# Transformer layers with several attention forms, expert mixtures and gated embeddings

A Trainium2 kernel in raw Bass, and a series of changes to it. Each change is traced through the code, then its result is given.

The kernel runs 256 tokens, as two tiles of 128 rows, through projections, four attention passes (`att_a`, `att_b`, `att_n`, `att_m`), a squared-ReLU feed-forward block, and two expert mixtures each followed by a gated embedding. SP streams weights from HBM into `ring`, four slots of 4096 columns, and refills a slot when the semaphore and count recorded in `freed` are reached. The Tensor engine accumulates in the eight PSUM banks of `bank`; the Scalar and Vector engines empty them, and the GpSimd engine stages attention operands and spreads expert weights. Every order between engines is an explicit semaphore count, with thresholds inside the `Fori` loops computed from the trip index.

## The kernel

This version passes the check below. Parts that the changes do not touch are left out, as marked.

~~~python
import math
import numpy as np
TOKENS, TILES, P = 256, 2, 128
D_MODEL, KB = 1024, 8
HEADS_A, DIM_A = 8, 64
Q_RANK, KV_RANK, NOPE, ROPE = 768, 256, 64, 32
DIM_B = NOPE + ROPE
IN_WIDTH = 3 * HEADS_A * DIM_A + Q_RANK + KV_RANK + ROPE
NSA_WIDTH = 1024 + 6 * 256 + 48
HEADS, KV_HEADS, DIM = 16, 4, 64
N_CMP, CMP_PAD = 15, 16
EXPERTS, GROUPS, PER_GROUP = 32, 4, 8
SPAN = 384
MASKED = -1e30
EPS = 1e-6
SLOTS, SLOT = 4, 4096
TABLE = {}
_at = 0
for _name, _width in (("ident", 128), ("dist", SPAN), ("causal", SPAN), ("cmp_bias", 512), ("cmp_valid", 128),
                      ("onehot", SPAN), ("log_count", SPAN), ("inv_freq", 16), ("neg_slope", 16),
                      ("rank4", 4), ("rank8", 8)):
    TABLE[_name] = (_at, _width)
    _at += _width
TABLE_WIDTH = _at
# ... lines 25 to 31 left out
    def put(name, value, rows=P):
        at, width = TABLE[name]
        t[:rows, at:at + width] = value.reshape(rows, width)
# ... lines 35 to 60 left out
def build_program(nc, a, out):
# ... lines 62 to 65 left out
    ALU, ACT, AX = mybir.AluOpType, mybir.ActivationFunctionType, mybir.AxisListType
    ds = bass.ds
    ctx = ExitStack()
    def sb(name, shape, dt=F32):
        return ctx.enter_context(nc.sbuf_tensor(name, shape, dt))
    def sem(name):
        return ctx.enter_context(nc.semaphore(name))
    bank = ctx.enter_context(nc.psum_tensor("bank", [P, 8, 512], F32))
# ... lines 74 to 79 left out
    mix = sb("mix", [P, TILES, D_MODEL])
    toep = sb("toep", [P, HEADS_A, SPAN])
    work = sb("work", [P, 3072])
    table = sb("table", [P, TABLE_WIDTH])
    stat = sb("stat", [P, 1400])
    zeros = sb("zeros", [P, 512])
    junk = sb("junk", [P, 768])
    eps = sb("eps", [P, 1])
    def const(name, n=P):
        at, width = TABLE[name]
        return table[0:n, at:at + width]
    ident = const("ident")
    proj = arena[:, 0:2 * 2624].rearrange("p (t n) -> p t n", t=TILES)
# ... lines 93 to 147 left out
    toep_dram = nc.dram_tensor("toep_dram", [HEADS_A * P * SPAN], F32).ap()
    cw_dram = nc.dram_tensor("cw_dram", [2, EXPERTS, TOKENS], F32).ap()
# ... lines 150 to 154 left out
    squares_summed, roots_taken, rows_scaled = sem("squares_summed"), sem("roots_taken"), sem("rows_scaled")
    turned, act_turned, dve_turned = sem("turned"), sem("act_turned"), sem("dve_turned")
    lin_made, act_took, dve_took = sem("lin_made"), sem("act_took"), sem("dve_took")
    squared, sums_ready, scale_ready = sem("squared"), sem("sums_ready"), sem("scale_ready")
    dve_step, pool_step, mix_step = sem("dve_step"), sem("pool_step"), sem("mix_step")
    bias_row_made, bias_row_ready = sem("bias_row_made"), sem("bias_row_ready")
    gains_scaled = sem("gains_scaled")
    pos_turned, pos_ready = sem("pos_turned"), sem("pos_ready")
    toep_spread, toep_ready = sem("toep_spread"), sem("toep_ready")
    angle_ready, sines_ready, latent_ready = sem("angle_ready"), sem("sines_ready"), sem("latent_ready")
    NAMES = ("staged", "front_turned", "act_front", "dve_front", "scores_made", "biased", "maxed", "probs_made",
             "probs_turned", "probT_ready", "values_made", "mixed")
    at_sem = {n: sem(n) for n in NAMES}
    (staged, front_turned, act_front, dve_front, scores_made, biased, maxed, probs_made, probs_turned, probT_ready,
     values_made, mixed) = (at_sem[n] for n in NAMES)
    c_scores, c_scored, c_shifted, c_exped, c_probs, c_turned, cT_ready, c_values, c_taken = (
        sem(n) for n in ("c_scores", "c_scored", "c_shifted", "c_exped", "c_probs", "c_turned", "cT_ready",
                         "c_values", "c_taken"))
    doubled, cmp_turned, blocks_made, cmp_hid_made, gelu_done = (
        sem(n) for n in ("doubled", "cmp_turned", "blocks_made", "cmp_hid_made", "gelu_done"))
# ... lines 175 to 187 left out
    def slot(n):
        return ring[:, n % SLOTS, :]
    def wait_landed(eng, n):
        eng.wait_ge(landed[n % SLOTS], 16 * (n // SLOTS + 1))
    lins = []
    took = {"act": 0, "dve": 0}
    def took_sem(engine):
        return act_took if engine == "act" else dve_took
    def linear(name, w, k, n_cols, operand, dest, kind, step=512):
        jobs = []
        for c0 in range(0, n_cols, step):
            width = min(step, n_cols - c0)
            n = len(chunks)
            src = w.rearrange("(p k) n -> p k n", k=k)[:, :, c0:c0 + width]
            view = slot(n)[:, 0:k * width].rearrange("p (k n) -> p k n", k=k)
            chunks.append((view, src))
            for s0 in range(0, width, 512):
                sw = min(512, width - s0)
                for t in range(TILES):
                    engine = "dve" if kind == "add" or (kind == "copy" and t == 1) else "act"
                    job = dict(m=len(lins), chunk=n, view=view[:, :, s0:s0 + sw], k=k, width=sw, t=t, operand=operand,
                               dest=dest[:, t, c0 + s0:c0 + s0 + sw], kind=kind, engine=engine, first=not jobs)
                    took[engine] += 1
                    job["took"] = took[engine]
                    lins.append(job)
                    jobs.append(job)
            freed.append((lin_made, len(lins)))
        return jobs
# ... lines 216 to 258 left out
    FF = 8
# ... lines 260 to 283 left out
    t_mix2 = turn(mix, KB, [(turned_x, None)])
    l_nsa_o = linear("nsa_o", a["a_w_out_2"][0], KB, D_MODEL, turned_x, h, "add")
    def expert_chunks(layer):
        first = len(chunks)
        for e in range(EXPERTS):
            chunks.append(("expert", layer, e))
            freed.append((down_made, layer * EXPERTS + e + 1))
        return first
    n_moe, t_moe, moe_first = [None, None], [None, None], [None, None]
    n_ple, t_ple, t_embed, l_embed, l_gate = ([None, None] for _ in range(5))
    def moe_and_ple(layer):
        n_moe[layer] = norm([(h, rows, D_MODEL)])
        t_moe[layer] = turn(rows, KB, [(turned_x, gains[f"ln_ffn{layer}"])])
        moe_first[layer] = expert_chunks(layer)
        t_embed[layer] = turn(embed[:, layer], 2, [(second_x[:, 0:2, :], None)])
        l_embed[layer] = linear("embed", a["ple_w_proj_2"][layer], 2, D_MODEL, second_x[:, 0:2, :], ple_y, "copy",
                                step=1024)
        n_ple[layer] = norm([(h, rows, D_MODEL)])
        t_ple[layer] = turn(rows, KB, [(turned_x, gains[f"ln_ple{layer}"])])
        l_gate[layer] = linear("gate", a["ple_w_gate_2"][layer], KB, D_MODEL, turned_x, ple_gate, "gate")
# ... lines 304 to 307 left out
    l_q = linear("q", a["b_w_q_2"][0], KB, D_MODEL, turned_x, moba_q, "copy")
    r_moba = root(40, DIM)
    t_mix3 = turn(mix, KB, [(turned_x, None)])
    l_moba_o = linear("moba_o", a["b_w_out_2"][0], KB, D_MODEL, turned_x, h, "add")
    moe_and_ple(1)
    assert stat_at[0] <= 1400
    attended = {n: 0 for n in NAMES}
    mix_steps = [0]
    def heads(view, n, d):
        return view.rearrange("p t (h d) -> p t h d", d=d)
    def scales(r, lo, n):
        return r["scale"].rearrange("p (t h) -> p t h", t=TILES)[:, :, lo:lo + n]
    def attention(times, dim, operands, cores, mix_at, mix_per_core):
        s = dict(times=times, dim=dim, operands=operands, cores=cores, mix_at=mix_at, base=dict(attended),
                 mix_base=mix_steps[0], mix_per=sum(mix_per_core), mix_before=[sum(mix_per_core[:i]) for i in
                                                                             range(len(mix_per_core))])
        n = len(cores)
        per = dict(staged=len(operands), front_turned=len(operands),
                   act_front=sum(o["engine"] == "act" for o in operands),
                   dve_front=sum(o["engine"] == "dve" for o in operands), mixed=n)
        for name in NAMES:
            attended[name] += per.get(name, 4 * n) * times
        s["per"] = per
        mix_steps[0] += s["mix_per"] * times
        return s
    def operand(src, scale, stage, dest, n, banks, gain, engine):
        return dict(src=src, scale=scale, stage=stage, dest=dest, n=n, banks=banks, gain=gain, engine=engine)
    qa = heads(proj[:, :, 0:512], 8, 64)
    ka = heads(proj[:, :, 512:1024], 8, 64)
    va = heads(proj[:, :, 1024:1536], 8, 64)
    att_a = attention(2, 64, [
        operand(qa, scales(r_a, 0, 8), staged_q[:, :, :, 0:64], qT, 4, (0, 1), head_gain[:, 0:1], "act"),
        operand(ka, scales(r_a, 8, 8), staged_k[:, :, :, 0:64], kT, 4, (2, 3), head_gain[:, 1:2], "dve"),
    ], [dict(kT=kT, shared=False, v=va, bias="toep", gate=None, add=False)], 0, [1])
    vb = heads(kvb, 8, 128)[:, :, :, 64:128]
    att_b = attention(2, DIM_B, [
        operand(heads(qb, 8, 96), scales(r_bq, 0, 8), staged_q, qT, 4, (0, 1), None, "act"),
        operand(heads(kb, 8, 96), scales(r_bk, 0, 8), staged_k, kT, 4, (2, 3), None, "dve"),
    ], [dict(kT=kT, shared=False, v=vb, bias="causal", gate=None, add=False)], 8, [1])
    nq = heads(proj[:, :, 0:1024], 16, 64)
    nks, nvs, nkw, nvw = (heads(proj[:, :, 1536 + 256 * i:1792 + 256 * i], 4, 64) for i in range(4))
    att_n = attention(4, 64, [
        operand(nq, scales(r_nsa, 0, 16), staged_q[:, :, :, 0:64], qT, 4, (0, 1), head_gain[:, 2:3], "act"),
        operand(nks, scales(r_nsa, 16, 4), staged_k[:, :, 0:1, 0:64], kT, 1, (2,), head_gain[:, 4:5], "dve"),
        operand(nkw, scales(r_nsa, 20, 4), staged_k2, kT2, 1, (3,), head_gain[:, 5:6], "act"),
    ], [dict(kT=kT, shared=True, v=nvs, bias="alibi", gate=1, add=True),
        dict(kT=kT2, shared=True, v=nvw, bias="alibi", gate=2, add=True)], 0, [3, 3])
    mq = heads(moba_q, 16, 64)
    mk = heads(moba_kv[:, :, 0:256], 4, 64)
    mv = heads(moba_kv[:, :, 256:512], 4, 64)
    att_m = attention(4, 64, [
        operand(mq, scales(r_moba, 0, 16), staged_q[:, :, :, 0:64], qT, 4, (0, 1), head_gain[:, 6:7], "act"),
        operand(mk, scales(r_moba, 16, 4), staged_k[:, :, 0:1, 0:64], kT, 1, (2,), head_gain[:, 7:8], "dve"),
    ], [dict(kT=kT, shared=True, v=mv, bias="alibi", gate=None, add=False)], 0, [1])
    small = []
    def load_small(dest, src):
        small.append((dest, src))
    load_small(table[:, :], a["table"])
    for name, src in (("norm_mix_g", a["norm_mix_g"]), ("norm_ffn_g", a["norm_ffn_g"]),
# ... lines 367 to 386 left out
        load_small(embed[:, i], a["p_2"][i, 0].rearrange("(t p) n -> p t n", p=P))
    load_small(rel[:, :], a["rel_bias"])
    load_small(pos_i[:, :], a["positions"][0].rearrange("(t p) -> p t", p=P))
    def wait_small(eng):
        eng.wait_ge(small_loaded, 16 * len(small))
    def act_norm(act, n):
        for i, (src, dest, width, r) in enumerate(n["parts"]):
            for t in range(TILES):
                nc.scalar.activation(dest[:, t, :], src[:, t, :], ACT.Square,
                                     accum_out=r["sum"][:, t:t + 1]).then_inc(squares_summed, 1)
            act.wait_ge(squares_summed, n["sums"] + TILES * (i + 1))
            act_root(act, r)
    def act_root(act, r):
        nc.scalar.activation(r["root"], r["sum"], ACT.Sqrt, scale=1.0 / r["dim"],
                             bias=eps[0:r["sum"].shape[0], 0:1]).then_inc(roots_taken, 1)
    dve_steps = [0]
    def dve_link(dve, ins):
        dve_steps[0] += 1
        ins.then_inc(dve_step, 1)
        dve.wait_ge(dve_step, dve_steps[0])
# ... lines 407 to 418 left out
    def dve_norm(dve, n):
        for i, (src, dest, _, r) in enumerate(n["parts"]):
            dve_root(dve, r)
            for t in range(TILES):
                nc.vector.tensor_scalar(dest[:, t, :], src[:, t, :], r["scale"][:, t:t + 1], None,
                                        ALU.mult).then_inc(rows_scaled, 1)
    def pe_turn(pe, jobs):
        for j in jobs:
            if j["m"] >= 4:
                before = turns[j["m"] - 4]
                pe.wait_ge(act_turned if before["engine"] == "act" else dve_turned, before["took"])
            b = 4 + j["m"] % 4
            for kk in range(2):
# ... lines 432 to 435 left out
    def take_turn(eng, jobs, engine):
        for j in jobs:
# ... lines 438 to 441 left out
            for dest, gain in j["dests"]:
# ... lines 443 to 446 left out
                for kk in range(2):
# ... lines 448 to 451 left out
                    else:
                        last = nc.vector.tensor_scalar(dest[:, k, :], src, gain[:, k:k + 1], None, ALU.mult)
            last.then_inc(act_turned if engine == "act" else dve_turned, 1)
    def wait_turned(eng, jobs):
        for engine, s in (("act", act_turned), ("dve", dve_turned)):
# ... lines 457 to 472 left out
    def take_linear(eng, jobs, engine):
        for j in jobs:
            if j["engine"] != engine:
                continue
            eng.wait_ge(lin_made, j["m"] + 1)
            src = bank[:, j["m"] % 4, 0:j["width"]]
            if j["kind"] == "add":
                nc.vector.tensor_tensor(j["dest"], j["dest"], src, ALU.add).then_inc(dve_took, 1)
            elif j["kind"] == "gate":
                nc.scalar.activation(j["dest"], src, ACT.Sigmoid).then_inc(act_took, 1)
            elif engine == "act":
                nc.scalar.copy(j["dest"], src).then_inc(act_took, 1)
            else:
                nc.vector.tensor_copy(j["dest"], src).then_inc(dve_took, 1)
    def wait_took(eng, jobs):
        for engine in ("act", "dve"):
            n = max((j["took"] for j in jobs if j["engine"] == engine), default=0)
            if n:
                eng.wait_ge(took_sem(engine), n)
    def pool_attention(pool, s):
        b, n_op = s["base"], len(s["operands"])
        with pool.Fori(0, s["times"]) as i:
            for o, x in enumerate(s["operands"]):
                pool.wait_ge(front_turned, b["front_turned"] + i * n_op)
                for t in range(TILES):
                    last = nc.gpsimd.tensor_tensor(
# ... lines 499 to 502 left out
    def pe_attention(pe, s, compressed=False):
        b, n_op, n_core, d = s["base"], len(s["operands"]), len(s["cores"]), s["dim"]
        with pe.Fori(0, s["times"]) as i:
            pe.wait_ge(biased, b["biased"] + i * (4 * n_core))
            for o, x in enumerate(s["operands"]):
                pe.wait_ge(staged, b["staged"] + i * n_op + (o + 1))
                for r in range(x["n"]):
                    for t in range(TILES):
                        to = bank[0:d, x["banks"][r // 2], (r % 2) * 256 + t * P:(r % 2) * 256 + (t + 1) * P]
                        if r == t == 0:
                            mm = nc.tensor.matmul(to, x["stage"][:, t, r, :], ident, start=True, stop=True)
                        else:
                            mm = nc.tensor.transpose(to, x["stage"][:, t, r, :], ident)
                mm.then_inc(front_turned, 1)
            pe.wait_ge(act_front, b["act_front"] + (i + 1) * s["per"]["act_front"])
            pe.wait_ge(dve_front, b["dve_front"] + (i + 1) * s["per"]["dve_front"])
            if compressed:
                pe_compressed(pe, i, b)
            for c, core in enumerate(s["cores"]):
                n0 = i * (4 * n_core) + 4 * c
                for r in range(4):
                    if c:
                        pe.wait_ge(biased, b["biased"] + n0 + (r - 3))
                    kr = 0 if core["shared"] else r
                    nc.tensor.matmul(bank[:, r, 0:P], qT[0:d, r, 0:P], core["kT"][0:d, kr, 0:P], start=True, stop=True)
                    nc.tensor.matmul(bank[:, r, P:SPAN], qT[0:d, r, P:2 * P], core["kT"][0:d, kr, :],
                                     start=True, stop=True).then_inc(scores_made, 1)
                def turn_probs(r):
                    pe.wait_ge(probs_made, b["probs_made"] + n0 + (r + 1))
# ... lines 532 to 537 left out
                def values(r):
                    pe.wait_ge(probT_ready, b["probT_ready"] + n0 + (r + 1))
                    if r == 0:
                        pe.wait_ge(mixed, b["mixed"] + i * n_core + c)
                    v = core["v"]
                    head = i if core["shared"] else i * 4 + r
# ... lines 544 to 553 left out
    def act_attention(act, s, compressed=False):
        b, n_core, d = s["base"], len(s["cores"]), s["dim"]
        mine = [(o, x) for o, x in enumerate(s["operands"]) if x["engine"] == "act"]
        with act.Fori(0, s["times"]) as i:
            act.wait_ge(scores_made, b["scores_made"] + i * (4 * n_core))
            for o, x in mine:
                take_front(act, x, i, s, o)
# ... lines 561 to 581 left out
    def take_front(eng, x, i, s, o):
        d, b = s["dim"], s["base"]
        eng.wait_ge(front_turned, b["front_turned"] + i * len(s["operands"]) + (o + 1))
        for n, bk in enumerate(x["banks"]):
            heads_here = min(2, x["n"] - 2 * n)
# ... lines 587 to 595 left out
            else:
                last = nc.vector.tensor_scalar(to, src, x["gain"], None, ALU.mult)
        last.then_inc(act_front if x["engine"] == "act" else dve_front, 1)
    def dve_attention(dve, s, compressed=False):
        b, n_core, d = s["base"], len(s["cores"]), s["dim"]
        with dve.Fori(0, s["times"]) as i:
            dve.wait_ge(scores_made, b["scores_made"] + i * (4 * n_core))
            for o, x in enumerate(s["operands"]):
                if x["engine"] == "dve":
# ... lines 605 to 607 left out
            for c, core in enumerate(s["cores"]):
                n0 = i * (4 * n_core) + 4 * c
                for r in range(4):
                    dve.wait_ge(scores_made, b["scores_made"] + n0 + (r + 1))
                    src = bank[:, r, 0:SPAN]
                    if core["bias"] == "toep":
# ... lines 614 to 618 left out
                    else:
                        ins = nc.vector.scalar_tensor_tensor(out=logit[:, r, :], in0=const("dist"),
                                                             scalar=const("neg_slope")[:, ds(i * 4 + r, 1)], in1=src,
                                                             op0=ALU.mult, op1=ALU.add)
                    ins.then_inc(biased, 1)
                    dve.wait_ge(biased, b["biased"] + n0 + (r + 1))
                    nc.vector.tensor_reduce(neg_max[:, r, 0:1], logit[:, r, 0:P], AX.X, ALU.max, negate=True)
                    nc.vector.tensor_reduce(neg_max[:, r, 1:2], logit[:, r, P:SPAN], AX.X, ALU.max,
                                            negate=True).then_inc(maxed, 1)
                step = s["mix_base"] + i * s["mix_per"] + s["mix_before"][c]
                dve.wait_ge(values_made, b["values_made"] + n0 + 4)
# ... lines 630 to 635 left out
                if core["gate"] is None:
                    nc.vector.tensor_tensor(here, values, shares, ALU.mult).then_inc(mixed, 1)
                else:
                    nc.vector.tensor_tensor(share4, share4, gates[:, :, ds(i * 4, 4), core["gate"]],
                                            ALU.mult).then_inc(mix_step, 1)
                    dve.wait_ge(mix_step, step + 2)
                    nc.vector.tensor_tensor(part[:, :, :].rearrange("p (t h) d -> p t h d", t=TILES), values, shares,
                                            ALU.mult).then_inc(mixed, 1)
                    dve.wait_ge(mixed, b["mixed"] + i * n_core + (c + 1))
                    nc.vector.tensor_tensor(here, here, part[:, :, :].rearrange("p (t h) d -> p t h d", t=TILES),
                                            ALU.add).then_inc(mix_step, 1)
                    dve.wait_ge(mix_step, step + 3)
    def pe_compressed(pe, i, b):
        pe.wait_ge(c_scored, i)
        for t in range(TILES):
            for r in range(4):
                at = (t * 4 + r) * CMP_PAD
                mm = nc.tensor.matmul(bank[:, 7, at:at + CMP_PAD], qT[0:64, r, t * P:(t + 1) * P],
                                      kcT[0:64, ds(i * CMP_PAD, CMP_PAD)], start=True, stop=True)
        mm.then_inc(c_scores, 1)
        pe.wait_ge(c_probs, i + 1)
        for j in range(8):
            mm = nc.tensor.transpose(bank[0:CMP_PAD, 4 + j // 4, (j % 4) * P:(j % 4 + 1) * P], cl[:, j, :], ident)
        mm.then_inc(c_turned, 1)
        pe.wait_ge(cT_ready, i + 1)
        pe.wait_ge(mixed, b["mixed"] + i * 2)
        for j in range(8):
            mm = nc.tensor.matmul(bank[:, 6, j * 64:(j + 1) * 64], cT[:, j, :], cmp_kv[:, 1, i, :], start=True,
                                  stop=True)
        mm.then_inc(c_values, 1)
        pe.wait_ge(c_taken, i + 1)
# ... lines 667 to 673 left out
    def dve_compressed(dve, i):
        n = [0]
        def link(ins):
            n[0] += 1
            ins.then_inc(c_steps, 1)
            dve.wait_ge(c_steps, i * 6 + n[0])
        dve.wait_ge(c_scores, i + 1)
        nc.vector.tensor_tensor(cl[:, :, :].rearrange("p j n -> p (j n)"), bank[:, 7, 0:128],
                                const("cmp_bias").rearrange("p (g n) -> p g n", g=4)[:, i, :],
                                ALU.add).then_inc(c_scored, 1)
        dve.wait_ge(c_scored, i + 1)
        link(nc.vector.tensor_reduce(share[:, :], cl[:, :, :], AX.X, ALU.max))
        nc.vector.tensor_tensor(cl[:, :, :], cl[:, :, :], share[:, :].unsqueeze(2).to_broadcast([P, 8, CMP_PAD]),
                                ALU.subtract).then_inc(c_shifted, 1)
        dve.wait_ge(c_exped, i + 1)
        nc.vector.tensor_tensor(cl[:, :, :].rearrange("p j n -> p (j n)"), cl[:, :, :].rearrange("p j n -> p (j n)"),
                                const("cmp_valid"), ALU.mult).then_inc(c_probs, 1)
# ... lines 691 to 707 left out
    def pe_ffn(pe):
        def up(c, n, value, hid_value):
            pe.wait_ge(landed[n % SLOTS], value)
            for half in range(2):
                b = 4 + 2 * (c % 2) + half
                if hid_value is not None:
                    pe.wait_ge(ff_relu_done, hid_value[half])
                for q in range(2):
                    f = 2 * half + q
                    for k in range(KB):
                        mm = nc.tensor.matmul(bank[:, b, q * 256:(q + 1) * 256],
                                              slot(n)[:, k * 512 + f * P:k * 512 + (f + 1) * P], turned_x[:, k, :],
                                              start=k == 0, stop=k == KB - 1)
                mm.then_inc(ff_up_made, 1)
        def down(c, n, value, hid_value):
            pe.wait_ge(landed[n % SLOTS], value)
            pe.wait_ge(ff_hid_ready, hid_value)
            for j in range(4):
                for t in range(TILES):
                    for half in range(2):
                        mm = nc.tensor.matmul(bank[:, 2 * t + half, :], ff_hid(c)[:, j, t * P:(t + 1) * P],
                                              slot(n)[:, j * 1024 + half * 512:j * 1024 + (half + 1) * 512],
                                              start=False, stop=False, skip_group_check=True)
            mm.then_inc(ff_down_made, 1)
        def at(n, i=0):
            return 16 * (n // SLOTS + 1) + i * 16
        f = ff_first
        up(0, f, at(f), None)
        with pe.Fori(0, 3) as i:
            for u in range(2):
                up(u + 1, f + 1 + 2 * u, at(f + 1 + 2 * u, i), (i * 4 + 1, i * 4 + 2) if u else (i * 4, i * 4))
                down(u, f + 2 + 2 * u, at(f + 2 + 2 * u, i), i * 4 + 2 * u + 2)
        up(7, f + 13, at(f + 13), (11, 12))
        down(6, f + 14, at(f + 14), 14)
        down(7, f + 15, at(f + 15), 16)
    def ff_hid(c):
        return work[:, (c % 2) * 1024:(c % 2 + 1) * 1024].rearrange("p (j n) -> p j n", j=4)
    def act_ffn(act):
        def relu(c, made, down_value):
            for half in range(2):
                act.wait_ge(ff_up_made, made + half + 1)
                if down_value is not None and half == 0:
                    act.wait_ge(ff_down_made, down_value)
                nc.scalar.activation(ff_hid(c)[:, 2 * half:2 * half + 2, :].rearrange("p j n -> p (j n)"),
                                     bank[:, 4 + 2 * (c % 2) + half, :], ACT.Relu).then_inc(ff_relu_done, 1)
        relu(0, 0, None)
        relu(1, 2, None)
        with act.Fori(0, 3) as i:
            for u in range(2):
                relu(u, i * 4 + (4 + 2 * u), i * 2 + (u + 1))
    def dve_ffn(dve):
        with dve.Fori(0, FF // 2) as i:
            for c in range(2):
                for half in range(2):
                    dve.wait_ge(ff_relu_done, i * 4 + (2 * c + half + 1))
                    x = ff_hid(c)[:, 2 * half:2 * half + 2, :].rearrange("p j n -> p (j n)")
                    nc.vector.tensor_tensor(x, x, x, ALU.mult).then_inc(ff_hid_ready, 1)
        add_banks(dve, ff_down_made, FF, ff_added)
    def add_banks(dve, s, value, signal):
        dve.wait_ge(s, value)
        for t in range(TILES):
            for half in range(2):
                cols = h[:, t, half * 512:(half + 1) * 512]
                nc.vector.tensor_tensor(cols, cols, bank[:, 2 * t + half, :], ALU.add).then_inc(signal, 1)
    def expert(slot_n):
        s = slot(slot_n)
# ... lines 774 to 779 left out
    def sp_experts(sp, layer):
        first = moe_first[layer]
        views = expert_views(layer)
        def load(u, e, before):
            s, n = (first + u) % SLOTS, first + u
            sp.wait_ge(*before)
            sp.dma_start(ring[:, s, 0:1024], views[0][:, e, :]).then_inc(landed[s], 16)
            sp.dma_start(ring[:, s, 1024:2048], views[1][:, e, :]).then_inc(up_landed[s], 16)
            sp.dma_start(ring[:, s, 2048:3072], views[2][:, e, :]).then_inc(down_landed[s], 16)
        for u in range(SLOTS):
            load(u, u, freed[first + u - SLOTS])
        with sp.Fori(0, EXPERTS // SLOTS - 1) as i:
            for u in range(SLOTS):
                load(u, i * SLOTS + (SLOTS + u), (down_made, layer * EXPERTS + u + 1 + i * SLOTS))
    def pe_experts(pe, layer):
        first, e0 = moe_first[layer], layer * EXPERTS
        def gate_up(u, i):
            n = first + u
            s = n % SLOTS
            gate, up, _ = expert(n)
            b = 4 + u % 2
            pe.wait_ge(landed[s], 16 * (n // SLOTS + 1) + i * 16)
            if not (isinstance(i, int) and i == 0 and u < 2):
                pe.wait_ge(hid_scaled, e0 + u - 1 + i * SLOTS)
            for k in range(KB):
                nc.tensor.matmul(bank[:, b, 0:256], gate[:, k, :], turned_x[:, k, :], start=k == 0, stop=k == KB - 1)
            pe.wait_ge(up_landed[s], 16 * (8 * layer + u // SLOTS + 1) + i * 16)
            for k in range(KB):
                mm = nc.tensor.matmul(bank[:, b, 256:512], up[:, k, :], turned_x[:, k, :], start=k == 0,
                                      stop=k == KB - 1)
            mm.then_inc(gateup_made, 1)
        def down(u, i):
            n = first + u
            s = n % SLOTS
            w = expert(n)[2]
            pe.wait_ge(down_landed[s], 16 * (8 * layer + u // SLOTS + 1) + i * 16)
            pe.wait_ge(hid_ready, e0 + u + 1 + i * SLOTS)
            for t in range(TILES):
                for half in range(2):
                    mm = nc.tensor.matmul(bank[:, 2 * t + half, :], moe_hid(u)[:, t * P:(t + 1) * P],
                                          w[:, half * 512:(half + 1) * 512], start=False, stop=False,
                                          skip_group_check=True)
            mm.then_inc(down_made, 1)
        gate_up(0, 0)
        gate_up(1, 0)
        down(0, 0)
        with pe.Fori(0, EXPERTS // SLOTS - 1) as i:
            for u in range(SLOTS):
                gate_up(u + 2, i)
                down(u + 1, i)
        last = EXPERTS - SLOTS
        for u in range(2, SLOTS):
            gate_up(last + u, 0)
            down(last + u - 1, 0)
        down(last + 3, 0)
    def moe_hid(u):
        return work[:, (u % 2) * 256:(u % 2 + 1) * 256]
    def silu_rows(u):
        return work[:, 512 + (u % 2) * 256:512 + (u % 2 + 1) * 256]
    def act_experts(act, layer):
        e0 = layer * EXPERTS
        with act.Fori(0, EXPERTS // 2) as i:
            for u in range(2):
                act.wait_ge(gateup_made, e0 + u + 1 + i * 2)
                nc.scalar.activation(silu_rows(u), bank[:, 4 + u, 0:256], ACT.Silu).then_inc(silu_done, 1)
    def dve_experts(dve, layer):
        e0 = layer * EXPERTS
        with dve.Fori(0, EXPERTS // SLOTS) as i:
            dve.wait_ge(cw_spread, 16 * (8 * layer + 1) + i * 16)
            for u in range(SLOTS):
                dve.wait_ge(silu_done, e0 + u + 1 + i * SLOTS)
                nc.vector.tensor_tensor(silu_rows(u), silu_rows(u), bank[:, 4 + u % 2, 256:512],
                                        ALU.mult).then_inc(hid_scaled, 1)
                dve.wait_ge(hid_scaled, e0 + u + 1 + i * SLOTS)
                if layer or u >= 2:
                    dve.wait_ge(down_made, e0 + u - 1 + i * SLOTS)
                elif u == 1:
                    dve.wait_ge(down_made, i * SLOTS)
                else:
                    dve.wait_ge(down_made, i * SLOTS)
                nc.vector.tensor_tensor(moe_hid(u), silu_rows(u), token_weight[:, i * SLOTS + u, :],
                                        ALU.mult).then_inc(hid_ready, 1)
        add_banks(dve, down_made, e0 + EXPERTS, moe_added)
    def pool_spread(pool, layer):
        pool.wait_ge(cwT_ready, layer + 1)
        pool.dma_start(cw_dram[layer], cwT[:, :]).then_inc(cw_stored, 16)
        pool.wait_ge(cw_stored, 16 * (layer + 1))
        src = cw_dram[layer].rearrange("e n -> (e n)")
        with pool.Fori(0, EXPERTS // SLOTS) as i:
            pool.dma_start(arena[:, ds(i * (SLOTS * TOKENS), SLOTS * TOKENS)],
                           src[ds(i * (SLOTS * TOKENS), SLOTS * TOKENS)].partition_broadcast(P)).then_inc(cw_spread, 16)
            pool.wait_ge(cw_spread, 16 * (8 * layer + 1) + i * 16)
# ... lines 872 to 887 left out
    def dve_route(dve, layer):
        v = nc.vector
        def link(ins):
            dve_link(dve, ins)
        def c1(at):
            return rt[:, :, at]
        def wide(x, n):
            return x.unsqueeze(2).to_broadcast([P, TILES, n])
# ... lines 896 to 940 left out
    def pe_moe_and_ple(pe, layer):
# ... lines 942 to 948 left out
        wait_turned(pe, t_embed[layer])
        pe.wait_ge(moe_added, 4 * (layer + 1))
        pe_linear(pe, l_embed[layer])
        pe.wait_ge(rows_scaled, n_ple[layer]["scaled"] + 2)
# ... lines 953 to 967 left out
    def dve_moe_and_ple(dve, layer):
# ... lines 969 to 972 left out
        take_turn(dve, t_embed[layer], "dve")
        dve.wait_ge(moe_added, 4 * (layer + 1))
        dve_norm(dve, n_ple[layer])
        take_linear(dve, l_embed[layer], "dve")
# ... lines 977 to 986 left out
    def sp_chunk(sp, n):
        if n >= SLOTS:
            sp.wait_ge(*freed[n - SLOTS])
        view, src = chunks[n]
        sp.dma_start(view, src).then_inc(landed[n % SLOTS], 16)
    @block.sync
    def _(sp):
        for t in range(TILES):
            sp.dma_start(h[:, t, :], a["x"][0, t * P:(t + 1) * P, :]).then_inc(x_loaded, 16)
        for n in range(moe_first[0]):
            sp_chunk(sp, n)
        sp_experts(sp, 0)
        for n in range(moe_first[0] + EXPERTS, moe_first[1]):
            sp_chunk(sp, n)
        sp_experts(sp, 1)
        for n in range(moe_first[1] + EXPERTS, len(chunks)):
            sp_chunk(sp, n)
        sp.wait_ge(ple_done, 4)
        for t in range(TILES):
            sp.dma_start(out[0, t * P:(t + 1) * P, :], h[:, t, :]).then_inc(stored, 16)
        sp.wait_ge(stored, 32)
    @block.gpsimd
    def _(pool):
        steps = [0]
        def link(ins):
            steps[0] += 1
            ins.then_inc(pool_step, 1)
            pool.wait_ge(pool_step, steps[0])
        g = nc.gpsimd
        g.memset(zeros[:, :], 0.0)
        g.memset(eps[:, :], EPS).then_inc(cleared, 1)
        for dest, src in small:
            pool.dma_start(dest, src, allow_slow_non_contiguous=True).then_inc(small_loaded, 16)
        pool.wait_ge(bias_row_ready, 1)
        pool.dma_start(toep_dram.rearrange("(h p n) -> h p n", h=HEADS_A, p=P),
                       bias_row[:, :].unsqueeze(1).to_broadcast([HEADS_A, P, SPAN])).then_inc(toep_spread, 16)
        pool.wait_ge(toep_spread, 16)
        pool.dma_start(toep[:, :, P:SPAN], bass.AP(toep_dram.tensor, 127, [[SPAN - 1, P], [P * SPAN, HEADS_A], [1, 256]])
                       ).then_inc(toep_ready, 16)
        pool.dma_start(toep[:, :, 0:P], bass.AP(toep_dram.tensor, 255, [[SPAN - 1, P], [P * SPAN, HEADS_A], [1, P]])
                       ).then_inc(toep_ready, 16)
        wait_took(pool, l_ukv)
        pool.wait_ge(squared, 4)
        pool.wait_ge(sines_ready, 2)
        wait_small(pool)
        q4, k4, kv4 = heads(qb, 8, 96), heads(kb, 8, 96), heads(kvb, 8, 128)
        sine, cosine = rope[:, 6], rope[:, 7]
        for t in range(TILES):
            g.tensor_tensor(k4[:, t, :, 0:NOPE], kv4[:, t, :, 0:NOPE],
                            gain_bk[:, 0:NOPE].unsqueeze(1).to_broadcast([P, 8, NOPE]), ALU.mult)
            g.tensor_tensor(rope_k[:, t, :], proj[:, t, 2560:2592], gain_bk[:, NOPE:DIM_B], ALU.mult)
            link(g.tensor_tensor(q4[:, t], q4[:, t], gain_bq[:, :].unsqueeze(1).to_broadcast([P, 8, DIM_B]), ALU.mult))
            for x1, x2, n in ((q4[:, t, :, NOPE:NOPE + 16], q4[:, t, :, NOPE + 16:DIM_B], 8),
                              (rope_k[:, t, 0:16].unsqueeze(1), rope_k[:, t, 16:32].unsqueeze(1), 1)):
                cos = cosine[:, t].unsqueeze(1).to_broadcast([P, n, 16])
                sin = sine[:, t].unsqueeze(1).to_broadcast([P, n, 16])
                tmp = rope_tmp[:, :, 0:n, :]
                g.tensor_tensor(tmp[:, 0], x1, cos, ALU.mult)
                g.tensor_tensor(tmp[:, 1], x2, sin, ALU.mult)
                g.tensor_tensor(tmp[:, 2], x2, cos, ALU.mult)
                link(g.tensor_tensor(tmp[:, 3], x1, sin, ALU.mult))
                g.tensor_tensor(x1, tmp[:, 0], tmp[:, 1], ALU.subtract)
                link(g.tensor_tensor(x2, tmp[:, 2], tmp[:, 3], ALU.add))
            link(g.tensor_copy(k4[:, t, :, NOPE:DIM_B], rope_k[:, t].unsqueeze(1).to_broadcast([P, 8, ROPE])))
        pool.wait_ge(scale_ready, 1)
        pool_attention(pool, att_a)
        pool.wait_ge(scale_ready, 3)
        pool_attention(pool, att_b)
        wait_took(pool, l_nsa)
        g.memset(blocks, 0.0).then_inc(blocks_cleared, 1)
        for i in range(2):
            for t in range(TILES):
                src = proj[:, t, 1024 + 256 * i:1280 + 256 * i].rearrange("p (g d) -> p g d", d=64)
                last = g.tensor_copy(rows[:, i, t * 512:(t + 1) * 512].rearrange("p (g x d) -> p g x d", g=4, x=2),
                                     src.unsqueeze(2).to_broadcast([P, 4, 2, 64]))
            last.then_inc(doubled, 1)
        pool.wait_ge(scale_ready, 4)
        pool_attention(pool, att_n)
        pool_spread(pool, 0)
        pool.wait_ge(scale_ready, 5)
        pool_attention(pool, att_m)
        pool_spread(pool, 1)
    @block.tensor
    def _(pe):
        pe.wait_ge(cleared, 1)
        wait_small(pe)
        nc.tensor.matmul(bank[0:HEADS_A, 0, 0:SPAN], rel[:, :], const("onehot", 32), start=True,
                         stop=True).then_inc(bias_row_made, 1)
        for i in range(2):
            mm = nc.tensor.transpose(bank[:, 1, i * 16:(i + 1) * 16], pos_rows[:, i, :], ident[0:16, 0:16])
        mm.then_inc(pos_turned, 1)
# ... lines 1078 to 1091 left out
        pe_attention(pe, att_b)
        pe.wait_ge(mixed, att_n["base"]["mixed"])
        pe_turn(pe, t_mix1)
        wait_turned(pe, t_mix1)
# ... lines 1096 to 1150 left out
        pe_attention(pe, att_m)
        pe.wait_ge(mixed, attended["mixed"])
        pe_turn(pe, t_mix3)
        wait_turned(pe, t_mix3)
        pe_linear(pe, l_moba_o)
        pe_moe_and_ple(pe, 1)
    @block.scalar
    def _(act):
        def squares(dest, src, last=False):
            ins = nc.scalar.activation(dest, src, ACT.Square)
            if last:
                ins.then_inc(squared, 1)
        act.wait_ge(cleared, 1)
        act.wait_ge(x_loaded, 32)
        act_norm(act, n_mix)
        act.wait_ge(angle_ready, 1)
        nc.scalar.activation(rope[:, 6], rope[:, 4], ACT.Sin).then_inc(sines_ready, 1)
        nc.scalar.activation(rope[:, 7], rope[:, 5], ACT.Sin).then_inc(sines_ready, 1)
        wait_small(act)
        act.wait_ge(gains_scaled, 2)
        take_turn(act, t_mix, "act")
        take_linear(act, l_in, "act")
        wait_took(act, l_in)
        act_norm(act, n_lat)
        work_a = work[:, 0:2048].rearrange("p (t n) -> p t n", t=TILES)
        for t in range(TILES):
# ... lines 1177 to 1238 left out
        act_moe_and_ple(act, 1)
    @block.vector
    def _(dve):
        v = nc.vector
        def link(ins):
            dve_link(dve, ins)
        dve.wait_ge(x_loaded, 32)
        dve_norm(dve, n_mix)
        wait_small(dve)
        dve.wait_ge(bias_row_made, 1)
        v.tensor_tensor(bias_row[:, :], bank[0:HEADS_A, 0, 0:SPAN], const("log_count", HEADS_A),
                        ALU.add).then_inc(bias_row_ready, 1)
        dve.wait_ge(pos_turned, 1)
        v.tensor_copy(cmp_pos[:, :, :].rearrange("p i j -> p (i j)"), bank[:, 1, 0:32]).then_inc(pos_ready, 1)
        for col in (2, 6):
            v.tensor_scalar(head_gain[:, col:col + 1], head_gain[:, col:col + 1], DIM ** -0.5, None,
                            ALU.mult).then_inc(gains_scaled, 1)
        link(v.tensor_copy(posf[:, :], pos_i[:, :]))
        for t in range(TILES):
            last = v.tensor_scalar(rope[:, 0, t], const("inv_freq"), posf[:, t:t + 1], None, ALU.mult)
        link(last)
        magic = 12582912.0
        p1 = 6.28125
# ... lines 1262 to 1339 left out
        dve.wait_ge(kc_turned, 1)
        v.tensor_scalar(kcT[:, :], bank[0:64, 4, 0:64], head_gain[:, 3:4], None, ALU.mult).then_inc(kcT_ready, 1)
        dve.wait_ge(gates_ready, 1)
        dve_attention(dve, att_n, compressed=True)
# ... lines 1344 to 1363 left out
INPUTS = (
# ... lines 1365 to 1371 left out
def kernel(**inputs):
# ... lines 1373 to 1379 left out
    for name, value in given.items():
        arrays[f"in_{name}"] = value
        aps[name] = nc.dram_tensor(f"in_{name}", value.shape, mybir.dt.from_np(value.dtype),
                                   kind="ExternalInput").ap()
    out = nc.dram_tensor("out_0", (1, TOKENS, D_MODEL), mybir.dt.float32, kind="ExternalOutput").ap()
# ... lines 1385 to 1388 left out
~~~

## The check

Each version is built for the chip and then run in the instruction-level simulator with its race detector on. The run must end, and the outputs must be finite and agree with the reference within bounds. A version can fail by a data race (a PSUM bank conflict among them), a semaphore race, a deadlock, NaN or inf, wrong values, a read of memory that it has not written, or a refusal by the build. The simulator fills memory that was never written with NaN and refuses most reads of bytes that still belong to an earlier tile.

## Change 1, to the kernel above

~~~diff
--- before.py
+++ after.py
@@ -1167,7 +1167,6 @@
         nc.scalar.activation(rope[:, 6], rope[:, 4], ACT.Sin).then_inc(sines_ready, 1)
         nc.scalar.activation(rope[:, 7], rope[:, 5], ACT.Sin).then_inc(sines_ready, 1)
         wait_small(act)
-        act.wait_ge(gains_scaled, 2)
         take_turn(act, t_mix, "act")
         take_linear(act, l_in, "act")
         wait_took(act, l_in)
~~~

The change removes the Scalar engine's wait on `gains_scaled` ahead of `take_turn` for `t_mix`, leaving the Vector engine's two scalings of `head_gain` and their increments in place. Two things are to be checked: whether the scaling of `head_gain` columns 2 and 6 is ordered before `take_front` reads them, and whether `l_in` writes banks 0 and 1 only after `bias_row` and `cmp_pos` are taken from them.

Vector scales `head_gain` columns 2 and 6 in `for col in (2, 6):`, and no `dve_attention` call is printed ahead of that loop. Vector's queue is strict FIFO, so every `biased` increment follows both scalings. PE waits for `b["biased"]` before it turns an operand: 16 for `att_n` (8 each from `att_a` and `att_b`) and 48 for `att_m`. `take_front` then waits on `front_turned`, so both columns are final when they are read.

Vector takes `bias_row` from bank 0 and `cmp_pos` from bank 1 ahead of those scalings. On Scalar, `act.wait_ge(angle_ready, 1)` and two `ACT.Sin` activations stand before the removed line. Their angles start from `rope[:, 0, t]`, made from `posf`, which Vector writes after both bank copies and both scalings; no Vector line printed before that signals `angle_ready`. Scalar therefore already stands behind both copies when it starts `take_turn(act, t_mix, "act")`. Every order that the removed wait handed on through that turn to `l_in` is still given.

Verdict: it passes the check.

Result: the version passed the check.

## Change 2, to the kernel above

~~~diff
--- before.py
+++ after.py
@@ -165,6 +165,8 @@
     NAMES = ("staged", "front_turned", "act_front", "dve_front", "scores_made", "biased", "maxed", "probs_made",
              "probs_turned", "probT_ready", "values_made", "mixed")
     at_sem = {n: sem(n) for n in NAMES}
+    OPENED = ("front_turned", "scores_made", "biased", "mixed")
+    OPEN = 2
     (staged, front_turned, act_front, dve_front, scores_made, biased, maxed, probs_made, probs_turned, probT_ready,
      values_made, mixed) = (at_sem[n] for n in NAMES)
     c_scores, c_scored, c_shifted, c_exped, c_probs, c_turned, cT_ready, c_values, c_taken = (
@@ -311,7 +313,7 @@
     l_moba_o = linear("moba_o", a["b_w_out_2"][0], KB, D_MODEL, turned_x, h, "add")
     moe_and_ple(1)
     assert stat_at[0] <= 1400
-    attended = {n: 0 for n in NAMES}
+    attended = {n: int(n in OPENED) for n in NAMES}
     mix_steps = [0]
     def heads(view, n, d):
         return view.rearrange("p t (h d) -> p t h d", d=d)
@@ -646,7 +648,7 @@
                                             ALU.add).then_inc(mix_step, 1)
                     dve.wait_ge(mix_step, step + 3)
     def pe_compressed(pe, i, b):
-        pe.wait_ge(c_scored, i)
+        pe.wait_ge(c_scored, i + OPEN)
         for t in range(TILES):
             for r in range(4):
                 at = (t * 4 + r) * CMP_PAD
@@ -681,7 +683,7 @@
         nc.vector.tensor_tensor(cl[:, :, :].rearrange("p j n -> p (j n)"), bank[:, 7, 0:128],
                                 const("cmp_bias").rearrange("p (g n) -> p g n", g=4)[:, i, :],
                                 ALU.add).then_inc(c_scored, 1)
-        dve.wait_ge(c_scored, i + 1)
+        dve.wait_ge(c_scored, i + (OPEN + 1))
         link(nc.vector.tensor_reduce(share[:, :], cl[:, :, :], AX.X, ALU.max))
         nc.vector.tensor_tensor(cl[:, :, :], cl[:, :, :], share[:, :].unsqueeze(2).to_broadcast([P, 8, CMP_PAD]),
                                 ALU.subtract).then_inc(c_shifted, 1)
@@ -711,7 +713,7 @@
             for half in range(2):
                 b = 4 + 2 * (c % 2) + half
                 if hid_value is not None:
-                    pe.wait_ge(ff_relu_done, hid_value[half])
+                    pe.wait_ge(ff_relu_done, hid_value + half)
                 for q in range(2):
                     f = 2 * half + q
                     for k in range(KB):
@@ -735,9 +737,9 @@
         up(0, f, at(f), None)
         with pe.Fori(0, 3) as i:
             for u in range(2):
-                up(u + 1, f + 1 + 2 * u, at(f + 1 + 2 * u, i), (i * 4 + 1, i * 4 + 2) if u else (i * 4, i * 4))
+                up(u + 1, f + 1 + 2 * u, at(f + 1 + 2 * u, i), i * 4 + (2 * u - 1 + OPEN))
                 down(u, f + 2 + 2 * u, at(f + 2 + 2 * u, i), i * 4 + 2 * u + 2)
-        up(7, f + 13, at(f + 13), (11, 12))
+        up(7, f + 13, at(f + 13), OPEN + 11)
         down(6, f + 14, at(f + 14), 14)
         down(7, f + 15, at(f + 15), 16)
     def ff_hid(c):
@@ -759,7 +761,7 @@
         with dve.Fori(0, FF // 2) as i:
             for c in range(2):
                 for half in range(2):
-                    dve.wait_ge(ff_relu_done, i * 4 + (2 * c + half + 1))
+                    dve.wait_ge(ff_relu_done, i * 4 + (OPEN + 2 * c + half + 1))
                     x = ff_hid(c)[:, 2 * half:2 * half + 2, :].rearrange("p j n -> p (j n)")
                     nc.vector.tensor_tensor(x, x, x, ALU.mult).then_inc(ff_hid_ready, 1)
         add_banks(dve, ff_down_made, FF, ff_added)
@@ -790,7 +792,7 @@
             load(u, u, freed[first + u - SLOTS])
         with sp.Fori(0, EXPERTS // SLOTS - 1) as i:
             for u in range(SLOTS):
-                load(u, i * SLOTS + (SLOTS + u), (down_made, layer * EXPERTS + u + 1 + i * SLOTS))
+                load(u, i * SLOTS + (SLOTS + u), (down_made, OPEN + layer * EXPERTS + u + 1 + i * SLOTS))
     def pe_experts(pe, layer):
         first, e0 = moe_first[layer], layer * EXPERTS
         def gate_up(u, i):
@@ -851,15 +853,10 @@
                 nc.vector.tensor_tensor(silu_rows(u), silu_rows(u), bank[:, 4 + u % 2, 256:512],
                                         ALU.mult).then_inc(hid_scaled, 1)
                 dve.wait_ge(hid_scaled, e0 + u + 1 + i * SLOTS)
-                if layer or u >= 2:
-                    dve.wait_ge(down_made, e0 + u - 1 + i * SLOTS)
-                elif u == 1:
-                    dve.wait_ge(down_made, i * SLOTS)
-                else:
-                    dve.wait_ge(down_made, i * SLOTS)
+                dve.wait_ge(down_made, OPEN + e0 + u - 1 + i * SLOTS)
                 nc.vector.tensor_tensor(moe_hid(u), silu_rows(u), token_weight[:, i * SLOTS + u, :],
                                         ALU.mult).then_inc(hid_ready, 1)
-        add_banks(dve, down_made, e0 + EXPERTS, moe_added)
+        add_banks(dve, down_made, OPEN + e0 + EXPERTS, moe_added)
     def pool_spread(pool, layer):
         pool.wait_ge(cwT_ready, layer + 1)
         pool.dma_start(cw_dram[layer], cwT[:, :]).then_inc(cw_stored, 16)
@@ -1068,6 +1065,9 @@
         pool_spread(pool, 1)
     @block.tensor
     def _(pe):
+        for s in (front_turned, scores_made):
+            pe.sem_inc(s, 1)
+        pe.sem_inc(down_made, OPEN)
         pe.wait_ge(cleared, 1)
         wait_small(pe)
         nc.tensor.matmul(bank[0:HEADS_A, 0, 0:SPAN], rel[:, :], const("onehot", 32), start=True,
@@ -1160,6 +1160,7 @@
             ins = nc.scalar.activation(dest, src, ACT.Square)
             if last:
                 ins.then_inc(squared, 1)
+        act.sem_inc(ff_relu_done, OPEN)
         act.wait_ge(cleared, 1)
         act.wait_ge(x_loaded, 32)
         act_norm(act, n_mix)
@@ -1242,6 +1243,9 @@
         v = nc.vector
         def link(ins):
             dve_link(dve, ins)
+        for s in (biased, mixed):
+            dve.sem_inc(s, 1)
+        dve.sem_inc(c_scored, OPEN)
         dve.wait_ge(x_loaded, 32)
         dve_norm(dve, n_mix)
         wait_small(dve)
~~~

The change starts several semaphores, `down_made` and `ff_relu_done` among them, above zero by opening increments and rewrites wait thresholds with `OPEN` or shifted bases. Two things are to be checked: whether the `freed` entries for experts let `sp_chunk` refill a `ring` slot only after its last `down` has read it, and whether `up` in `pe_ffn` overwrites a bank only after its previous Relu.

`down_made` opens at 2, so the `down` of layer-0 expert e brings it to e + 3, while that expert's `freed` entry asks for e + 1. SP's last wait in `sp_experts(sp, 0)`, at i = 6 and u = 3, is for 30, which is `down` 27. The single "embed" chunk next writes columns 0 to 2047 of expert 28's slot; `gate_up` 28 read those before `down` 27, and PE matmuls complete in program order. The first "gate" chunk then writes all 4096 columns of expert 29's slot, and its entry asks for 30, already reached. `gate_up` 29 comes after `down` 27, so its first matmul may still read the slot during that DMA.

`ff_relu_done` opens at 2, and the two Relus of chunk m raise it to 2m + 3 and 2m + 4. `up` waits for 4i + 1 + half before reusing the banks of chunk 2i - 1, for 4i + 3 + half after chunk 2i, and for 13 + half after chunk 5. Each names the Relu concerned, or for chunk 1, which has none before it, the opening count, so this place holds. The refill of expert 29's slot is a data race.

Verdict: it fails with a data race.

Result: the version failed with a data race.

~~~text
RaceCondition: Single-core race (core 0)
WRITE(ring) without proper synchronization with prior op READ(ring) which is PE instruction #2082, but this WRITE is only synchronized with PE instructions through #2081. The current op is SDMA packets on HWDGE queue of SP (qSPDynamicHW) engines 0,1,2,3,4,5,6,7,8,9,10,11,12,13,14,15 (#136 on engine 0).
Prior Instruction I-2302 :  PE Matmult wait:S[hid_scaled]>=R[PE_tmp_2293] out=[dt.float32@bank_set+2560:[[4096, 128], [1, 256]]] in=[dt.float32@turned_x_set:[[2048, 128], [1, 256]], dt.float32@ring_set+8192:[[16384, 128], [1, 128]]] start_tensor_calc=True stop_tensor_calc=False tile_size=(128, 128) tile_position=(0, 0) 
[cut]
~~~

## Change 3, on top of change 1

~~~diff
--- before.py
+++ after.py
@@ -83,7 +83,7 @@
     table = sb("table", [P, TABLE_WIDTH])
     stat = sb("stat", [P, 1400])
     zeros = sb("zeros", [P, 512])
-    junk = sb("junk", [P, 768])
+    junk = sb("junk", [P, D_MODEL])
     eps = sb("eps", [P, 1])
     def const(name, n=P):
         at, width = TABLE[name]
@@ -158,7 +158,6 @@
     squared, sums_ready, scale_ready = sem("squared"), sem("sums_ready"), sem("scale_ready")
     dve_step, pool_step, mix_step = sem("dve_step"), sem("pool_step"), sem("mix_step")
     bias_row_made, bias_row_ready = sem("bias_row_made"), sem("bias_row_ready")
-    gains_scaled = sem("gains_scaled")
     pos_turned, pos_ready = sem("pos_turned"), sem("pos_ready")
     toep_spread, toep_ready = sem("toep_spread"), sem("toep_ready")
     angle_ready, sines_ready, latent_ready = sem("angle_ready"), sem("sines_ready"), sem("latent_ready")
@@ -330,34 +329,35 @@
         s["per"] = per
         mix_steps[0] += s["mix_per"] * times
         return s
-    def operand(src, scale, stage, dest, n, banks, gain, engine):
-        return dict(src=src, scale=scale, stage=stage, dest=dest, n=n, banks=banks, gain=gain, engine=engine)
+    def operand(src, scale, stage, dest, n, banks, gain, gain_scale, engine):
+        return dict(src=src, scale=scale, stage=stage, dest=dest, n=n, banks=banks, gain=gain, gain_scale=gain_scale,
+                    engine=engine)
     qa = heads(proj[:, :, 0:512], 8, 64)
     ka = heads(proj[:, :, 512:1024], 8, 64)
     va = heads(proj[:, :, 1024:1536], 8, 64)
     att_a = attention(2, 64, [
-        operand(qa, scales(r_a, 0, 8), staged_q[:, :, :, 0:64], qT, 4, (0, 1), head_gain[:, 0:1], "act"),
-        operand(ka, scales(r_a, 8, 8), staged_k[:, :, :, 0:64], kT, 4, (2, 3), head_gain[:, 1:2], "dve"),
+        operand(qa, scales(r_a, 0, 8), staged_q[:, :, :, 0:64], qT, 4, (0, 1), head_gain[:, 0:1], 1.0, "act"),
+        operand(ka, scales(r_a, 8, 8), staged_k[:, :, :, 0:64], kT, 4, (2, 3), head_gain[:, 1:2], 1.0, "dve"),
     ], [dict(kT=kT, shared=False, v=va, bias="toep", gate=None, add=False)], 0, [1])
     vb = heads(kvb, 8, 128)[:, :, :, 64:128]
     att_b = attention(2, DIM_B, [
-        operand(heads(qb, 8, 96), scales(r_bq, 0, 8), staged_q, qT, 4, (0, 1), None, "act"),
-        operand(heads(kb, 8, 96), scales(r_bk, 0, 8), staged_k, kT, 4, (2, 3), None, "dve"),
+        operand(heads(qb, 8, 96), scales(r_bq, 0, 8), staged_q, qT, 4, (0, 1), None, 1.0, "act"),
+        operand(heads(kb, 8, 96), scales(r_bk, 0, 8), staged_k, kT, 4, (2, 3), None, 1.0, "dve"),
     ], [dict(kT=kT, shared=False, v=vb, bias="causal", gate=None, add=False)], 8, [1])
     nq = heads(proj[:, :, 0:1024], 16, 64)
     nks, nvs, nkw, nvw = (heads(proj[:, :, 1536 + 256 * i:1792 + 256 * i], 4, 64) for i in range(4))
     att_n = attention(4, 64, [
-        operand(nq, scales(r_nsa, 0, 16), staged_q[:, :, :, 0:64], qT, 4, (0, 1), head_gain[:, 2:3], "act"),
-        operand(nks, scales(r_nsa, 16, 4), staged_k[:, :, 0:1, 0:64], kT, 1, (2,), head_gain[:, 4:5], "dve"),
-        operand(nkw, scales(r_nsa, 20, 4), staged_k2, kT2, 1, (3,), head_gain[:, 5:6], "act"),
+        operand(nq, scales(r_nsa, 0, 16), staged_q[:, :, :, 0:64], qT, 4, (0, 1), head_gain[:, 2:3], 0.125, "act"),
+        operand(nks, scales(r_nsa, 16, 4), staged_k[:, :, 0:1, 0:64], kT, 1, (2,), head_gain[:, 4:5], 1.0, "dve"),
+        operand(nkw, scales(r_nsa, 20, 4), staged_k2, kT2, 1, (3,), head_gain[:, 5:6], 1.0, "act"),
     ], [dict(kT=kT, shared=True, v=nvs, bias="alibi", gate=1, add=True),
         dict(kT=kT2, shared=True, v=nvw, bias="alibi", gate=2, add=True)], 0, [3, 3])
     mq = heads(moba_q, 16, 64)
     mk = heads(moba_kv[:, :, 0:256], 4, 64)
     mv = heads(moba_kv[:, :, 256:512], 4, 64)
     att_m = attention(4, 64, [
-        operand(mq, scales(r_moba, 0, 16), staged_q[:, :, :, 0:64], qT, 4, (0, 1), head_gain[:, 6:7], "act"),
-        operand(mk, scales(r_moba, 16, 4), staged_k[:, :, 0:1, 0:64], kT, 1, (2,), head_gain[:, 7:8], "dve"),
+        operand(mq, scales(r_moba, 0, 16), staged_q[:, :, :, 0:64], qT, 4, (0, 1), head_gain[:, 6:7], 0.125, "act"),
+        operand(mk, scales(r_moba, 16, 4), staged_k[:, :, 0:1, 0:64], kT, 1, (2,), head_gain[:, 7:8], 1.0, "dve"),
     ], [dict(kT=kT, shared=True, v=mv, bias="alibi", gate=None, add=False)], 0, [1])
     small = []
     def load_small(dest, src):
@@ -390,9 +390,9 @@
     def wait_small(eng):
         eng.wait_ge(small_loaded, 16 * len(small))
     def act_norm(act, n):
-        for i, (src, dest, width, r) in enumerate(n["parts"]):
+        for i, (src, _, width, r) in enumerate(n["parts"]):
             for t in range(TILES):
-                nc.scalar.activation(dest[:, t, :], src[:, t, :], ACT.Square,
+                nc.scalar.activation(junk[:, 0:width], src[:, t, :], ACT.Square,
                                      accum_out=r["sum"][:, t:t + 1]).then_inc(squares_summed, 1)
             act.wait_ge(squares_summed, n["sums"] + TILES * (i + 1))
             act_root(act, r)
@@ -508,11 +508,9 @@
                 pe.wait_ge(staged, b["staged"] + i * n_op + (o + 1))
                 for r in range(x["n"]):
                     for t in range(TILES):
-                        to = bank[0:d, x["banks"][r // 2], (r % 2) * 256 + t * P:(r % 2) * 256 + (t + 1) * P]
-                        if r == t == 0:
-                            mm = nc.tensor.matmul(to, x["stage"][:, t, r, :], ident, start=True, stop=True)
-                        else:
-                            mm = nc.tensor.transpose(to, x["stage"][:, t, r, :], ident)
+                        mm = nc.tensor.transpose(
+                            bank[0:d, x["banks"][r // 2], (r % 2) * 256 + t * P:(r % 2) * 256 + (t + 1) * P],
+                            x["stage"][:, t, r, :], ident)
                 mm.then_inc(front_turned, 1)
             pe.wait_ge(act_front, b["act_front"] + (i + 1) * s["per"]["act_front"])
             pe.wait_ge(dve_front, b["dve_front"] + (i + 1) * s["per"]["dve_front"])
@@ -1249,9 +1247,6 @@
                         ALU.add).then_inc(bias_row_ready, 1)
         dve.wait_ge(pos_turned, 1)
         v.tensor_copy(cmp_pos[:, :, :].rearrange("p i j -> p (i j)"), bank[:, 1, 0:32]).then_inc(pos_ready, 1)
-        for col in (2, 6):
-            v.tensor_scalar(head_gain[:, col:col + 1], head_gain[:, col:col + 1], DIM ** -0.5, None,
-                            ALU.mult).then_inc(gains_scaled, 1)
         link(v.tensor_copy(posf[:, :], pos_i[:, :]))
         for t in range(TILES):
             last = v.tensor_scalar(rope[:, 0, t], const("inv_freq"), posf[:, t:t + 1], None, ALU.mult)
~~~

The change sends `act_norm`'s squares to a wider `junk`, replaces the scaling of `head_gain` and `gains_scaled` with a `gain_scale` operand field, and makes every front turn a transpose. Two things are to be checked: whether every access to `junk` is ordered against `act_norm`'s writes, and whether the factor 0.125 reaches `qT` through `take_front` in `att_n` and `att_m`.

Both trips of `for t in range(TILES):` in `act_norm` now write `junk[:, 0:width]`, where `dest[:, t, :]` had given each its own block. The only wait on `squares_summed` stands after the loop. The Trainium skill, "ScalarE: Activation LUTs", says that back-to-back ACTIVATEs overlap, so issue order does not finish the first write before the second. `act_norm(act, n_mix)` thus writes the same bytes twice with no semaphore between: a write against a write. No printed line reads these squares, and the sums go to separate columns, so, as far as the printed lines show, this breaks the race detector's rule without harming values on a chip.

`operand` stores `gain_scale`, 0.125 for `nq` and `mq`, but no changed line reads it, and `take_front` is unchanged from the version it starts from, where the field did not exist. The scalings by `DIM ** -0.5`, also 0.125, are deleted, so `qT` in `att_n` and `att_m` is eight times too large. That second fault shows only when outputs are compared; the race is met first, at Scalar's first two activations.

Verdict: it fails with a data race.

Result: the version failed with a data race.

~~~text
RaceCondition: Single-core race (core 0)
WRITE(junk) without proper synchronization with prior op WRITE(junk) which is Activation instruction #1, but this WRITE is only synchronized with Activation instructions through #0.
Prior Instruction I-3071 : ACT Activation wait:S[x_loaded]>=32 out=[dt.float32@junk_set:[[1024, 128], [1, 1024]], dt.float32@stat_set:[[1400, 128], [1, 1]]] in=[dt.float32@h_set:[[2048, 128], [1, 1024]], 0, 1, 0] func=ActivationFunctionType.Square  update:S[squares_summed]++1
Current Instruction I-3072 : ACT Activation out=[dt.float32@junk_set:[[1024, 128], [1, 1024]], dt.float32@stat_set+1:[[1400, 128], [1, 1]]] in=[dt.float32@h_set+1024:[[2048, 128], [1, 1024]], 0, 1, 0] func=ActivationFunctionType.Square  update:S[squares_summed]++1
~~~

## Change 4, to the kernel above

~~~diff
--- before.py
+++ after.py
@@ -506,13 +506,12 @@
             pe.wait_ge(biased, b["biased"] + i * (4 * n_core))
             for o, x in enumerate(s["operands"]):
                 pe.wait_ge(staged, b["staged"] + i * n_op + (o + 1))
+                wait_small(pe)
                 for r in range(x["n"]):
                     for t in range(TILES):
-                        to = bank[0:d, x["banks"][r // 2], (r % 2) * 256 + t * P:(r % 2) * 256 + (t + 1) * P]
-                        if r == t == 0:
-                            mm = nc.tensor.matmul(to, x["stage"][:, t, r, :], ident, start=True, stop=True)
-                        else:
-                            mm = nc.tensor.transpose(to, x["stage"][:, t, r, :], ident)
+                        mm = nc.tensor.transpose(
+                            bank[0:d, x["banks"][r // 2], (r % 2) * 256 + t * P:(r % 2) * 256 + (t + 1) * P],
+                            x["stage"][:, t, r, :], ident)
                 mm.then_inc(front_turned, 1)
             pe.wait_ge(act_front, b["act_front"] + (i + 1) * s["per"]["act_front"])
             pe.wait_ge(dve_front, b["dve_front"] + (i + 1) * s["per"]["dve_front"])
~~~

The change makes every operand turn in `pe_attention` a transpose, including the first, formerly a matmul against `ident`, and adds `wait_small` after each `staged` wait. Two things are to be checked: whether the first transpose leaves in `bank` the values that `take_front` expects, and whether the repeated wait on `small_loaded` inside the `Fori` loop can be met in every iteration.

Both forms read `x["stage"][:, t, r, :]` and `ident`. The matmul gave the stage transposed times identity; the Trainium skill, "TensorE: Matmul & The Clock Gate", describes a transpose as that same product in transpose mode. For operands with n = 4, the kernel above already fills the second bank of the pair (r = 2 and 3) by transposes alone, over columns where score matmuls had left data, so no opening matmul is needed to overwrite. Each turn has its own 128 columns, at most four to a bank. `mm.then_inc(front_turned, 1)` still sits on the last turn, and PE matmuls complete in order, so `take_front` finds every block.

`wait_small` asks for `16 * len(small)`, a constant, as `small` is complete before the blocks are built. Pool's loop adds 16 per entry, and PE already waits for that total at the top of its block. Nothing printed lowers the count, and neighbouring thresholds such as `b["staged"] + i * n_op + (o + 1)` grow across trips without a reset. The 4 + 4 + 12 + 8 = 28 added waits are therefore all met on arrival.

Verdict: it passes the check.

Result: the version passed the check.

## Change 5, to the kernel above

~~~diff
--- before.py
+++ after.py
@@ -165,6 +165,8 @@
     NAMES = ("staged", "front_turned", "act_front", "dve_front", "scores_made", "biased", "maxed", "probs_made",
              "probs_turned", "probT_ready", "values_made", "mixed")
     at_sem = {n: sem(n) for n in NAMES}
+    OPENED = ("front_turned", "scores_made", "biased", "mixed")
+    OPEN = 2
     (staged, front_turned, act_front, dve_front, scores_made, biased, maxed, probs_made, probs_turned, probT_ready,
      values_made, mixed) = (at_sem[n] for n in NAMES)
     c_scores, c_scored, c_shifted, c_exped, c_probs, c_turned, cT_ready, c_values, c_taken = (
@@ -287,7 +289,7 @@
         first = len(chunks)
         for e in range(EXPERTS):
             chunks.append(("expert", layer, e))
-            freed.append((down_made, layer * EXPERTS + e + 1))
+            freed.append((down_made, OPEN + layer * EXPERTS + e + 1))
         return first
     n_moe, t_moe, moe_first = [None, None], [None, None], [None, None]
     n_ple, t_ple, t_embed, l_embed, l_gate = ([None, None] for _ in range(5))
@@ -311,7 +313,7 @@
     l_moba_o = linear("moba_o", a["b_w_out_2"][0], KB, D_MODEL, turned_x, h, "add")
     moe_and_ple(1)
     assert stat_at[0] <= 1400
-    attended = {n: 0 for n in NAMES}
+    attended = {n: int(n in OPENED) for n in NAMES}
     mix_steps = [0]
     def heads(view, n, d):
         return view.rearrange("p t (h d) -> p t h d", d=d)
@@ -646,7 +648,7 @@
                                             ALU.add).then_inc(mix_step, 1)
                     dve.wait_ge(mix_step, step + 3)
     def pe_compressed(pe, i, b):
-        pe.wait_ge(c_scored, i)
+        pe.wait_ge(c_scored, i + OPEN)
         for t in range(TILES):
             for r in range(4):
                 at = (t * 4 + r) * CMP_PAD
@@ -681,7 +683,7 @@
         nc.vector.tensor_tensor(cl[:, :, :].rearrange("p j n -> p (j n)"), bank[:, 7, 0:128],
                                 const("cmp_bias").rearrange("p (g n) -> p g n", g=4)[:, i, :],
                                 ALU.add).then_inc(c_scored, 1)
-        dve.wait_ge(c_scored, i + 1)
+        dve.wait_ge(c_scored, i + (OPEN + 1))
         link(nc.vector.tensor_reduce(share[:, :], cl[:, :, :], AX.X, ALU.max))
         nc.vector.tensor_tensor(cl[:, :, :], cl[:, :, :], share[:, :].unsqueeze(2).to_broadcast([P, 8, CMP_PAD]),
                                 ALU.subtract).then_inc(c_shifted, 1)
@@ -711,7 +713,7 @@
             for half in range(2):
                 b = 4 + 2 * (c % 2) + half
                 if hid_value is not None:
-                    pe.wait_ge(ff_relu_done, hid_value[half])
+                    pe.wait_ge(ff_relu_done, hid_value + half)
                 for q in range(2):
                     f = 2 * half + q
                     for k in range(KB):
@@ -735,9 +737,9 @@
         up(0, f, at(f), None)
         with pe.Fori(0, 3) as i:
             for u in range(2):
-                up(u + 1, f + 1 + 2 * u, at(f + 1 + 2 * u, i), (i * 4 + 1, i * 4 + 2) if u else (i * 4, i * 4))
+                up(u + 1, f + 1 + 2 * u, at(f + 1 + 2 * u, i), i * 4 + (2 * u - 1 + OPEN))
                 down(u, f + 2 + 2 * u, at(f + 2 + 2 * u, i), i * 4 + 2 * u + 2)
-        up(7, f + 13, at(f + 13), (11, 12))
+        up(7, f + 13, at(f + 13), OPEN + 11)
         down(6, f + 14, at(f + 14), 14)
         down(7, f + 15, at(f + 15), 16)
     def ff_hid(c):
@@ -759,7 +761,7 @@
         with dve.Fori(0, FF // 2) as i:
             for c in range(2):
                 for half in range(2):
-                    dve.wait_ge(ff_relu_done, i * 4 + (2 * c + half + 1))
+                    dve.wait_ge(ff_relu_done, i * 4 + (OPEN + 2 * c + half + 1))
                     x = ff_hid(c)[:, 2 * half:2 * half + 2, :].rearrange("p j n -> p (j n)")
                     nc.vector.tensor_tensor(x, x, x, ALU.mult).then_inc(ff_hid_ready, 1)
         add_banks(dve, ff_down_made, FF, ff_added)
@@ -1068,6 +1070,9 @@
         pool_spread(pool, 1)
     @block.tensor
     def _(pe):
+        for s in (front_turned, scores_made):
+            pe.sem_inc(s, 1)
+        pe.sem_inc(down_made, OPEN)
         pe.wait_ge(cleared, 1)
         wait_small(pe)
         nc.tensor.matmul(bank[0:HEADS_A, 0, 0:SPAN], rel[:, :], const("onehot", 32), start=True,
@@ -1160,6 +1165,7 @@
             ins = nc.scalar.activation(dest, src, ACT.Square)
             if last:
                 ins.then_inc(squared, 1)
+        act.sem_inc(ff_relu_done, OPEN)
         act.wait_ge(cleared, 1)
         act.wait_ge(x_loaded, 32)
         act_norm(act, n_mix)
@@ -1242,6 +1248,9 @@
         v = nc.vector
         def link(ins):
             dve_link(dve, ins)
+        for s in (biased, mixed):
+            dve.sem_inc(s, 1)
+        dve.sem_inc(c_scored, OPEN)
         dve.wait_ge(x_loaded, 32)
         dve_norm(dve, n_mix)
         wait_small(dve)
~~~

The change gives several semaphores opening increments, including `OPEN` on `down_made`, and shifts thresholds in attention, `pe_ffn`, `dve_ffn` and the experts' `freed` entries. Two things are to be checked: whether `ff_relu_done` thresholds in `up` cover the last Relu on each bank, and whether `down_made` waits in `sp_experts`, `dve_experts` and `add_banks` hold until the `down` matmuls they depend on finish.

`act.sem_inc(ff_relu_done, OPEN)` adds 2, so the Relus of chunk m bring the count to 2m + 3 and 2m + 4. `up` of chunk 2i + 1 follows chunk 2i - 1 in its banks and waits for 4i + 1 + half; chunk 2i + 2 waits for 4i + 3 + half, and chunk 7 for 13 + half. Each threshold is the last Relu on that bank, or for chunk 1, which has none before it, the opening count, so this place holds.

`pe.sem_inc(down_made, OPEN)` starts `down_made` at 2, but the loop in `sp_experts` still asks for `layer * EXPERTS + u + 1 + i * SLOTS`. After loading experts 0 to 3, the trip i = 0, u = 0 asks for 1, already met, and sends expert 4's gate weights into `ring[:, s, 0:1024]`, where expert 0's load may still be in flight. The Trainium skill, "DMA: Bandwidth & Descriptors", leaves two writes on one queue unordered until a completion semaphore is awaited. These writes race.

`add_banks` also falls short: its 32 for layer 0 is reached after 30 `down` calls. That comes only after every expert's Silu, so the `ring` race is met first.

Verdict: it fails with a data race.

Result: the version failed with a data race.

~~~text
RaceCondition: Single-core race (core 0)
WRITE(ring) without proper synchronization with prior op WRITE(ring) that updates landed1 to 160, but this WRITE only waited on landed1 >= 144. Both are SDMA packets (numbered per (queue, engine) ring, over the whole run, in the order their producers registered them): prior is packets on HWDGE queue of SP (qSPDynamicHW) engines 0,1,2,3,4,5,6,7,8,9,10,11,12,13,14,15 (#39 on engine 0); current is packets on HWDGE queue of SP (qSPDynamicHW) engines 0,1,2,3,4,5,6,7,8,9,10,11,12,13,14,15 (#51 on engine 0): same ring (engine 0), but no packet from #39 up to (not including) #51 carries DMB or WB, and [cut]
[cut]
~~~
